# A change to a kernel

A Trainium2 kernel in raw Bass. Each change is traced through the code before it is run; then its result is given, and at the end why.

## The inputs

From the reference program:

~~~python
D_MODEL = 1024
BATCH = 1
SEQ = 512
DEPTH = 1
HEAD_DIM = 64
GROUP_WIDTH = D_MODEL // 4
MIX_WIDTH = 4 * GROUP_WIDTH
N_GROUP_HEADS = GROUP_WIDTH // HEAD_DIM
SHORT_CONV_K = 3
DSWA_CONFIGS = ((128, 1), (512, 4), (2048, 16))
POOL_WINDOWS = (2, 4, 8, 16)
POOL_GROUP = GROUP_WIDTH // len(POOL_WINDOWS)
ROPE_THETA = 500000.0
ROPE_DIM = HEAD_DIM // 4
Q_BLOCK = 128
MEM_LEN = 256
XA_HEADS = 4
XA_HEAD_DIM = D_MODEL // XA_HEADS
D_FF = ((8 * D_MODEL // 3 + 127) // 128) * 128
FFN_CONV_K = 3
RMS_EPS = 1e-6
NEG_INF = -1e30
FORGET_BIAS_INIT = 3.0
N_IN = 3 * GROUP_WIDTH + 3 * GROUP_WIDTH + 3 * GROUP_WIDTH + N_GROUP_HEADS + GROUP_WIDTH
DEPTH_2 = 2
N_A = DEPTH_2 // 2
N_B = DEPTH_2 - N_A
CHUNK = 128
D_GATE = D_MODEL
N_GROUPS = 8
GROUP_DIM = D_GATE // N_GROUPS
N_HEADS = 8
V_DIM = 2 * HEAD_DIM
QK_WIDTH = N_HEADS * 2 * HEAD_DIM
V_WIDTH = N_HEADS * V_DIM
D_FF_2 = int(math.ceil(8 * D_MODEL / 3 / 256) * 256)
EPS = 1e-6
_drawn_inputs = setup_inputs
def setup_inputs(seed=0):
    out = dict(first_inputs(seed))
    for name, value in second_inputs(seed + 1).items():
        if name != "x":
            out[name + "_2"] = value
    return out
def setup_inputs(seed=0):
    import zlib
    import numpy as np
    out = dict(_drawn_inputs(seed))
    spreads = {}
    factors = {'b_forget': 64.0,
     'pool_scale': 5.366,
     'g_xa': 8.0,
     'g_mem': 8.0,
     'g_ffn': 3.279,
     'b_norm_2': 3.349,
     'b_lambda_2': 5.808,
     'b_subln_2': 3.457}
    for name, (base, spread) in spreads.items():
        noise = np.random.default_rng([zlib.crc32(name.encode()), seed]).standard_normal(out[name].shape)
        drawn = base * np.exp(spread * noise) if base else spread * noise
        out[name] = __import__('jax').numpy.asarray(drawn.astype(out[name].dtype))
    for name, factor in factors.items():
        out[name] = (out[name] * factor).astype(out[name].dtype)
    return out
~~~

## The kernel

This version passes the check below. Parts that the changes do not touch are left out, as marked.

~~~python
import math
from contextlib import ExitStack
import numpy as np
import concourse.bass as bass
from concourse import mybir
F32 = mybir.dt.float32
F32R = mybir.dt.float32r
I32 = mybir.dt.int32
ALU = mybir.AluOpType
ACT = mybir.ActivationFunctionType
AX = mybir.AxisListType
P = 128
D = 1024
S = 512
KC = D // P
M = 256
MB = M // P
TB = S // P
HD = 64
FF = 2816
FC = FF // P
# ... lines 22 to 32 left out
ROPE_DIM = HD // 4
# ... lines 34 to 56 left out
def stored(u):
# ... lines 58 to 71 left out
CAT = {}
# ... lines 73 to 83 left out
def bass_two_blocks(nc, weights, x_cols, mem_cols, positions, params, consts, dil_table, head_rows, alibi_table, head_picks,
# ... lines 85 to 88 left out
    def stage(name, *signals):
        return {s: sem(f"{name}_{s}") for s in signals}
# ... lines 91 to 99 left out
    with ctx:
# ... lines 101 to 109 left out
        r_rows = sb("r_rows", [P, TB])
        rms_rows = sb("rms_rows", [P, TB])
# ... lines 112 to 118 left out
        r_cols = sb("r_cols", [P, S])
        squares = sb("squares", [P, 2, S])
        square_sum = sb("square_sum", [P, S])
# ... lines 122 to 137 left out
        memory = dict(
            sq=sb("mem_sq", [P, 2, M], F32, m_ctx), acc=sb("mem_acc", [P, M], F32, m_ctx),
            diagonal=sb("mem_diagonal", [P, M], F32, m_ctx), rms_rows=sb("mem_rms_rows", [P, MB], F32, m_ctx),
            r_cols=sb("mem_r_cols", [P, M], F32, m_ctx), r_rows=sb("mem_r_rows", [P, MB], F32, m_ctx))
# ... lines 142 to 185 left out
        xa.update(q=sb("xa_q", [P, KC, S], F32, c_ctx))
# ... lines 187 to 213 left out
        da["late"] = sb("da_late", [P, KC, S], F32R, late_ctx)
# ... lines 215 to 241 left out
        result = sb("result", [P, KC, S], F32, o_ctx)
        o_ctx.close()
        ps = ctx.enter_context(nc.psum_tensor("ps", [P, 8, S], F32))
        ident = con[:, CAT["ident"]:CAT["ident"] + P]
        ones = con[:, CAT["ones"]:CAT["ones"] + P]
        causal = con[:, CAT["causal"]:CAT["causal"] + P]
        def column(name, c=0, rows=slice(0, P)):
            return par[rows, bass.ds(AT[name] + c, 1)]
# ... lines 250 to 257 left out
        x_ready = sem("x_ready")
        xg_hi_ready = sem("xg_hi_ready")
        xg_ready = sem("xg_ready")
        sq_ready = sem("squares_ready")
        summed = sem("squares_summed")
        sums_ready = sem("square_sums_ready")
        rms_ready = sem("rms_ready")
# ... lines 265 to 268 left out
        w_in = stage("w_in", "evacuated", "v_ready")
        gate = stage("gate", "steps", "abs_exp", "c", "turned", "rows")
        rot = stage("rope", "steps", "trig", "swapped", "prod", "prod_cos", "done")
        small = stage("mixer", "steps", "conv", "pooled", "product", "hi")
        mix_ready = sem("mix_ready")
        a1 = stage("at1", "staged_hi", "staged", "v_staged", "scores", "least", "exps", "inv", "probs", "turned", "pt_hi", "pt",
                   "pv", "out_hi", "bias", "bias_steps")
        a2 = stage("at2", "staged_hi", "staged", "v_staged", "scores", "least", "exps", "inv", "probs", "turned", "pt_hi", "pt",
                   "pv", "out_hi", "out")
        a3 = stage("at3", "staged_hi", "staged", "v_staged", "scores", "least", "exps", "inv", "second", "weighed", "probs",
                   "turned", "pt_hi", "pt", "pv", "out", "bias", "sq", "summed", "rms", "spread", "normed", "out_hi",
                   "out_lo")
        lams = stage("lambda", "dots", "exps_done")
        mem = stage("mem", "hi", "lo", "sq", "summed", "sums", "rms", "r", "k_ready", "values", "v_ready")
        xqs = stage("xq", "ready")
        ffn_stages = {"up": stage("up", "scaled", "tapped", "steps", "gated", "product", "hid_hi", "hid", "zero"),
                      "gu": stage("gu", "scaled", "gated", "product", "hid_hi", "hid")}
        GATED = {"gu0": 0, "gu1": FC}
        a_in = stage("a_in", "scaled", "u", "v", "steps", "v_sq", "std", "normed", "v_hi", "v_lo",
                     "w", "w_hi", "w_lo", "first", "z_done", "z", "product", "hi", "ready")
        kv = stage("kv", "v", "qk", "xb_hi", "xb", "zero")
        proj_sums = sem("residual_sums")
        early = stage("early", "first", "added")
        EARLY = tuple(name for name, _ in UNITS if name.endswith("_early"))
# ... lines 293 to 302 stand in the diff
        IDLE_PRODUCTS = 13
        ROWS = {"mix": 0, "first": 1, "a": 2, "kv": 3}
        MIX_EARLY_BANKS = (3, 2, 4, 5, 4, 5, 4, 5)
        block = ctx.enter_context(nc.Block())
        @block.sync
        def _(sp):
            sp.dma_start(par[:], params).then_inc(loads["input"], 16)
            sp.dma_start(x[:, 0:2, :], x_cols[:, 0:2, :]).then_inc(loads["input"], 16)
            sp.dma_start(w_raw[:, 0, :], weights[0]).then_inc(w_loaded[0], 16)
            sp.dma_start(x[:, 2:KC // 2, :], x_cols[:, 2:KC // 2, :]).then_inc(loads["second"], 16)
            sp.dma_start(x[:, KC // 2:, :], x_cols[:, KC // 2:, :]).then_inc(loads["rest"], 16)
            sp.dma_start(w_raw[:, 1, :], weights[1]).then_inc(w_loaded[1], 16)
            def rows(u):
                sp.wait_ge(w_ready, u - 1)
                sp.dma_start(w_raw[:, u % 2, :], weights[stored(u)]).then_inc(w_loaded[u % 2], 16)
            def rows_of(u0, u1):
# ... lines 319 to 321 left out
                if u1 - u0 >= 4:
                    with sp.Fori(u0 // 2, u1 // 2) as i:
                        for s in range(2):
                            sp.wait_ge(w_ready, i * 2 + (s - 1))
                            sp.dma_start(w_raw[:, s, :], weights[bass.ds(i * 2 + s + stored(u0) - u0, 1), :, :].rearrange("u p n -> p (u n)")
# ... lines 327 to 330 left out
            def last_columns(u1):
                for f in range(LAST):
                    u = u1 - LAST + f
                    sp.wait_ge(w_ready, u - 1)
                    sp.dma_start(w_raw[:, u % 2, :].rearrange("p (k n) -> p k n", k=LAST),
                                 weights[stored(u1 - LAST):stored(u1 - LAST) + LAST, :, 2 * P * f:2 * P * (f + 1)].rearrange("k p n -> p k n")
                                 ).then_inc(w_loaded[u % 2], 16)
            def row_pairs(u0):
                for f in range(LAST):
                    u, k, half = u0 + f, 2 * (f // 2), slice(S * (f % 2), S * (f % 2 + 1))
                    sp.wait_ge(w_ready, u - 1)
                    sp.dma_start(w_raw[:, u % 2, :].rearrange("p (k n) -> p k n", k=2),
                                 weights[stored(u0) + k:stored(u0) + k + 2, :, half].rearrange("k p n -> p k n")
                                 ).then_inc(w_loaded[u % 2], 16)
            done = 2
            for name, n in UNITS:
                if name in RESIDUALS or name in EARLY:
                    rows_of(done, FIRST[name] + n - LAST)
                    if name == "xo_early":
                        row_pairs(FIRST[name])
                    else:
# ... lines 352 to 359 stand in the diff
        def _(pe):
            def product(to, wh, wl, xh, xl, start, stop):
                nc.tensor.matmul(to, wh, xh, start=start, stop=False)
                nc.tensor.matmul(to, wh, xl, start=False, stop=False)
                return nc.tensor.matmul(to, wl, xh, start=False, stop=stop)
            def tile(s, k):
                return w_hi[:, s, k * P:(k + 1) * P], w_lo[:, s, k * P:(k + 1) * P]
            def panel(u, i, to, hi, lo, chunks_ready=None, half_way=None):
# ... lines 368 to 371 left out
                for k in range(KC):
                    if k == KC // 2:
                        if u == 0:
                            pe.wait_ge(w_ready, 1)
                        if half_way is not None:
                            half_way()
                    if chunks_ready is not None:
# ... lines 379 to 382 left out
            def square_sums(norm, bank, rows_bank=None, sums=square_sum):
                pe.wait_ge(summed, KC * (NORM[norm] + 1))
                nc.tensor.matmul(ps[:, bank, :], ones, sums[:], start=True, stop=True).then_inc(sums_ready, 1)
                if rows_bank is not None:
                    for b in range(TB):
                        mm = nc.tensor.matmul(ps[:, rows_bank, b:b + 1], sums[:, b * P:(b + 1) * P],
                                              ones[:, 0:1], start=True, stop=True)
# ... lines 390 to 447 left out
            def hidden(name, norm, st, base):
# ... lines 449 to 454 left out
                pe.wait_ge(st["scaled"], before + 2)
                panel(u0 + 3, None, ps[:, base + 1, :], xg_hi, xg_lo)
                with pe.Fori(1, FC - 1) as i:
                    for s in range(2):
                        pe.wait_ge(st["scaled"], at(before + s + 1, i, 2))
# ... lines 460 to 563 left out
            def memory_half(t):
                m, half = t // 2, t % 2
# ... lines 566 to 570 left out
                        mm = nc.tensor.matmul(ps[:, 5, block_], ones, memory["diagonal"][:, block_], start=True, stop=True)
# ... lines 572 to 727 left out
            def spatial_group(g):
# ... lines 729 to 732 left out
                for b in range(TB):
                    if g == 0:
                        pe.wait_ge(a_in["v_lo"], b + 1)
                    bank, cols = 4 + 2 * (g % 2) + b // 2, b % 2 * 2 * P
# ... lines 737 to 741 left out
            for p in range(2, KC):
                pe.wait_ge(a_in["scaled"], p - 1)
# ... lines 744 to 763 left out
            pe.wait_ge(r_ready, NORM["kv"] + 1)
            pe.wait_ge(rows_ready, ROWS["kv"] + 1)
            pe.wait_ge(x_ready, KC * NORM["kv"])
# ... lines 767 to 792 left out
            def heads_turned(g, bank):
# ... lines 794 to 797 left out
                mm.then_inc(a3["spread"], 1)
            def head_spread(h, bank):
# ... lines 800 to 805 left out
                nc.tensor.matmul(ps[:, bank, :], pick, lo, start=False, stop=True).then_inc(a3["spread"], 1)
# ... lines 807 to 814 left out
            def diff_item(n):
# ... lines 816 to 840 left out
                def weigh(n):
                    s, pair = n // TB, n % TB // 2
# ... lines 843 to 878 left out
                if n in COLUMN_ITEMS:
                    output_column(COLUMN_ITEMS.index(n))
# ... lines 881 to 889 left out
            for h, bank in ((4, 1), (5, 2), (6, 0), (7, 1)):
                if h == 7:
                    pe.wait_ge(a3["normed"], 5)
                head_spread(h, bank)
            output_column(7)
            into_residual("bo", KC, 4, da["xb_hi"], da["xb_lo"], a3["out_lo"], lambda k: k + 1,
                          {0: (a3["pt"], 4 * N_DIFF), 2: (a3["out"], N_DIFF + 1), 3: (early["added"], ADDED["bo_early"] + KC - 1),
                           4: (a3["normed"], N_DIFF), 7: (early["added"], ADDED["bo_early"] + KC)}, LAST)
            st = ffn_stages["gu"]
            hidden("gu1", "ffn1", st, 4)
# ... lines 900 to 917 stand in the diff
                if u >= N_UNITS:
                    return
                act.wait_ge(w_loaded[u % 2], at(16 * (u // 2 + 1), i, 16))
                if u >= 2:
                    act.wait_ge(used, at(u - 1, i, 2))
                nc.scalar.activation(w_hi[:, u % 2, :], w_raw[:, u % 2, :], ACT.Copy).then_inc(w_hi_ready, 1)
            def norm_input(norm, gain, finals_only=False, first_split=None):
                n = NORM[norm]
                for c in range(KC):
                    act.wait_ge(x_ready, KC * (n - 1) + c + 1)
                    if not finals_only:
                        nc.scalar.activation(xg_hi[:, c, :], x[:, c, :], ACT.Copy, scale=column(gain, c)).then_inc(xg_hi_ready, 1)
                    k = KC * n + c
                    if first_split is not None and c % 2:
# ... lines 932 to 939 stand in the diff
                    act.wait_ge(a_in["first"], 4)
                    nc.scalar.activation(first["sums"][:], first["sums"][:], ACT.Sqrt, bias=column("eps"), scale=1.0 / D).then_inc(rms_ready, 1)
                    nc.scalar.activation(first["sums_rows"][:], first["sums_rows"][:], ACT.Sqrt, bias=column("eps"),
                                         scale=1.0 / D).then_inc(rows_rms_ready, 1)
                    return
# ... lines 945 to 950 stand in the diff
                if rows_bank is not None:
                    act.wait_ge(rows_sums_ready, ROWS[norm] + 1)
                nc.scalar.activation(square_sum[:], ps[:, bank, :], ACT.Sqrt, bias=column("eps"), scale=1.0 / D).then_inc(rms_ready, 1)
                if rows_bank is not None:
                    if ROWS[norm]:
                        act.wait_ge(rows_ready, ROWS[norm])
                    nc.scalar.activation(rms_rows[:], ps[:, rows_bank, 0:TB], ACT.Sqrt, bias=column("eps"),
                                         scale=1.0 / D).then_inc(rows_rms_ready, 1)
            def into_residual(name, n, norm, gain, done=0):
# ... lines 960 to 970 left out
                norm_input(norm, gain, gain is None, u0 + n - LAST + 2)
            act.wait_ge(small["steps"], 1)
            nc.scalar.activation(rope["win"][:, 0:16], rope["pad"][:, 0:16], ACT.Copy)
            act.wait_ge(loads["input"], 2 * 16)
            u0 = FIRST["w_in"]
            for c in range(KC):
# ... lines 977 to 980 left out
                nc.scalar.activation(xg_hi[:, c, :], x[:, c, :], ACT.Copy, scale=column("g_mix", c)).then_inc(xg_hi_ready, 1)
                if c == 0:
                    act.wait_ge(w_loaded[0], 16)
                    nc.scalar.activation(w_hi[:, 0, 0:S], w_raw[:, 0, 0:S], ACT.Copy).then_inc(first_half, 1)
                if c == 1:
                    nc.scalar.activation(w_hi[:, 0, S:], w_raw[:, 0, S:], ACT.Copy).then_inc(w_hi_ready, 1)
# ... lines 987 to 989 left out
            for c in range(KC):
# ... lines 991 to 994 left out
                nc.scalar.activation(squares[:, c % 2, :], x[:, c, :], ACT.Square).then_inc(sq_ready, 1)
# ... lines 996 to 1007 left out
            nc.scalar.activation(rope["g1"][0:N_FORGET, :], mix["proj"][0:N_FORGET, 0, :], ACT.Abs,
                                 bias=column("b_forget", 0, slice(0, N_FORGET))).then_inc(gate["abs_exp"], 1)
            act.wait_ge(gate["abs_exp"], 1)
            nc.scalar.activation(rope["g2"][0:N_FORGET, :], rope["g1"][0:N_FORGET, :], ACT.Exp, scale=-1.0).then_inc(gate["abs_exp"], 1)
# ... lines 1012 to 1019 left out
            for c in range(GC):
                act.wait_ge(small["conv"], c + 1)
                nc.scalar.activation(mix["hi"][:, c, :], mix["proj"][:, 1 + c, :], ACT.Copy).then_inc(small["hi"], 1)
            for c in range(GC):
                act.wait_ge(small["product"], c + 1)
                nc.scalar.activation(mix["hi"][:, GC + c, :], ps[:, c, :], ACT.Copy, scale=column("pool_scale", c)).then_inc(small["hi"], 1)
# ... lines 1026 to 1028 left out
            nc.scalar.activation(mix["nci"][:].rearrange("p b h -> p (b h)"), ps[:, 2, 0:TB * N_FORGET], ACT.Copy,
                                 scale=-1.0).then_inc(gate["rows"], 1)
            def gate_rows(h):
# ... lines 1032 to 1034 left out
                nc.scalar.activation(mix["proj"][:, 1 + h, :], ps[:, 6 + h % 2, :], ACT.Copy).then_inc(gate["rows"], 1)
# ... lines 1036 to 1040 left out
            act.dma_start(square_sum[:], mem_cols[:, 4:6, :].rearrange("p c t -> p (c t)")).then_inc(loads["later"], 16)
# ... lines 1042 to 1046 left out
            def stage_part(g, name, src, scale):
                to = at1[f"{name}{g % 2}"].rearrange("p (a n) -> p a n", a=src.shape[1])
                return nc.scalar.activation(to, src, ACT.Copy, scale=scale).then_inc(a1["staged_hi"], 1)
# ... lines 1050 to 1066 left out
            def hi(t):
# ... lines 1068 to 1071 left out
                nc.scalar.activation(turned_probs(t)[0][:, 0:w], ps[:, 2 + t % 2, 0:w], ACT.Copy).then_inc(a1["pt_hi"], 1)
            def output(g):
                act.wait_ge(a1["pv"], 8 * (g + 1))
                for h in range(2):
                    rows = slice(HD * h, HD * h + HD)
                    nc.scalar.activation(mix["hi"][rows, 4 + g, :], ps[0:HD, 4 + h, :], ACT.Copy).then_inc(a1["out_hi"], 1)
            def memory_in(c):
                if c == 0:
                    act.wait_ge(loads["later"], N_MEM * 16)
                nc.scalar.activation(mem_split(xg_hi, c), mem_input(c), ACT.Copy, scale=column("g_mem", c)).then_inc(mem["hi"], 1)
                if c >= 2:
                    act.wait_ge(mem["summed"], c - 1)
                nc.scalar.activation(memory["sq"][:, c % 2, :], mem_input(c), ACT.Square).then_inc(mem["sq"], 1)
            def memory_out(t):
                if t == 1:
                    act.wait_ge(mem["sums"], 1)
                    nc.scalar.activation(memory["rms_rows"][:], ps[:, 5, M:M + MB], ACT.Sqrt, bias=column("eps"),
                                         scale=1.0 / D).then_inc(mem["rms"], 1)
                if t == 2:
                    act.wait_ge(mem["sums"], 2)
                    nc.scalar.activation(memory["r_cols"][:], ps[:, 5, 0:M], ACT.Copy).then_inc(mem["rms"], 1)
                m = t // 2 - 1
                if t % 2 == 0 and 0 <= m < 2 * KC:
                    if m in (KC + 3, KC + 7):
                        h = (m - KC) // 4
                        act.wait_ge(mem["r"], 1)
                        for b in range(MB):
# ... lines 1099 to 1102 left out
                            nc.scalar.activation(xa["v"][:, b, h * S:(h + 1) * S], ps[:, 6 + b, :], ACT.Copy,
                                                 scale=memory["r_rows"][:, b:b + 1]).then_inc(mem["v_ready"], 1)
# ... lines 1105 to 1194 left out
            def conv_turn(i, first):
# ... lines 1196 to 1198 left out
                for s, (src, to) in enumerate(((ffn["ua"], ffn["ta"]), (ffn["ug"], ffn["tg"]))):
# ... lines 1200 to 1204 left out
                    nc.scalar.activation(to[:], src[:, 2:S + 2], ACT.Copy,
                                         scale=column("w_ffconv", at(2 * 2 * FC + s * FC, i, 1))).then_inc(st["tapped"], 1)
# ... lines 1207 to 1231 left out
            for h in range(2):
# ... lines 1233 to 1240 left out
                for b in range(TB):
                    bank = ((2, 3, 4, 5), (6, 7, 0, 1))[h][b]
                    nc.scalar.activation(sg["v"][:, b, h * S:(h + 1) * S], ps[:, bank, :], ACT.Gelu_apprx_tanh,
                                         scale=r_rows[:, b:b + 1], accum_out=sg["v_sum"][:, b, h:h + 1]).then_inc(a_in["v"], 1)
            u0 = FIRST["a_u"]
            def gelu(p):
                act.wait_ge(a_in["scaled"], p + 1)
                nc.scalar.activation(sg["u"][:, p, :], sg["u"][:, p, :], ACT.Gelu_apprx_tanh).then_inc(a_in["u"], 1)
            def v_hi(b):
                act.wait_ge(a_in["normed"], b + 1)
                nc.scalar.activation(sg["v_hi"][:, b, :], sg["v"][:, b, :], ACT.Copy).then_inc(a_in["v_hi"], 1)
            def product_hi(g):
                act.wait_ge(a_in["product"], g + 1)
                nc.scalar.activation(sg["hi"][:, g, :], sg["u"][:, g, :], ACT.Copy).then_inc(a_in["hi"], 1)
            for b in range(TB):
                act.wait_ge(a_in["steps"], 2)
                nc.scalar.activation(sg["hi"][:, 2 * b:2 * b + 2, :], sg["v"][:, b, :].rearrange("p (a n) -> p a n", a=2),
                                     ACT.Square, bias=sg["mean"][:, b:b + 1], accum_out=sg["v_sq"][:, b:b + 1]).then_inc(a_in["v_sq"], 1)
# ... lines 1259 to 1261 left out
            nc.scalar.activation(sg["std"][:], sg["v_sq"][:], ACT.Sqrt, bias=column("eps"), scale=1.0 / D).then_inc(a_in["std"], 1)
# ... lines 1263 to 1276 left out
            def swiglu(name, norm, base):
# ... lines 1278 to 1280 left out
                def turn(i, first):
                    act.wait_ge(st["scaled"], at(2 * done + 1, i, 2))
# ... lines 1283 to 1287 left out
                    nc.scalar.activation(ffn["hi"][:, bass.ds(at(0, i, 1), 1), :].rearrange("p a n -> p (a n)"), ffn["h"][:],
                                         ACT.Copy).then_inc(st["hid_hi"], 1)
# ... lines 1290 to 1299 left out
            for h in range(2):
                for u in range(u0 + 4 * h + 2 * (h == 0), u0 + 4 * h + 4):
                    split(u + 2)
                    if h:
                        for c in range(2 * (u - u0 - 4), 2 * (u - u0 - 4) + 2):
                            nc.scalar.activation(da["xb_hi"][:, c, :], x[:, c, :], ACT.Copy,
                                                 scale=column("b_norm", c)).then_inc(kv["xb_hi"], 1)
                act.wait_ge(used, u0 + 4 * h + 4)
                act.wait_ge(rows_ready, ROWS["kv"] + 1)
                for b in range(TB):
                    bank = ((2, 3, 4, 5), (6, 7, 0, 1))[h][b]
                    nc.scalar.activation(da["v"][:, b, h * S:(h + 1) * S], ps[:, bank, :], ACT.Copy,
                                         scale=r_rows[:, b:b + 1]).then_inc(kv["v"], 1)
# ... lines 1313 to 1315 left out
            def diff_item(n):
                def hi(n):
# ... lines 1318 to 1322 left out
                    nc.scalar.activation(turned_pair(s, b // 2)[0][:, 0:b + 1, b % 2, :],
                                         ps[:, 4 + n % 2, 0:w].rearrange("p (j n) -> p j n", n=P), ACT.Copy).then_inc(a3["pt_hi"], 1)
# ... lines 1325 to 1331 left out
                def second(n):
# ... lines 1333 to 1335 left out
                    nc.scalar.activation(at3["e"][:, k, 0:w], at3["e"][:, k, 0:w], ACT.Copy,
                                         scale=at3["second"][:, k:k + 1]).then_inc(a3["weighed"], 1)
                def output(h):
                    act.wait_ge(a3["pv"], 2 * (h + 1))
                    nc.scalar.activation(da["o"][:, h, :], ps[:, 6, :], ACT.Copy).then_inc(a3["out"], 1)
# ... lines 1341 to 1350 left out
                if n == 8:
                    act.wait_ge(r_ready, NORM["kv"] + 1)
                    act.dma_start(square_sum[0:4, :], head_picks[0:4, 0:4 * P]).then_inc(loads["later"], 16)
                if n >= 11 and n % TB == 3:
                    head_square(n // TB - 2)
                if n == 24:
                    act.wait_ge(kv["qk"], 2 * N_DIFF - 1)
                    act.wait_ge(loads["later"], (N_MEM + N_SPATIAL_TABLES + 2) * 16)
                    nc.scalar.activation(head_picks_r, square_sum[0:4, :], ACT.Copy).then_inc(a3["rms"], 1)
# ... lines 1360 to 1373 left out
            def head_square(h):
# ... lines 1375 to 1378 left out
                nc.scalar.activation(head_squares(h), da["o"][:, h, :].rearrange("p (b t) -> p b t", b=TB),
                                     ACT.Square).then_inc(a3["sq"], 1)
            def heads_rms(g):
                act.wait_ge(a3["summed"], 4 * (g + 1))
                nc.scalar.activation(head_r[:, 16 * g:16 * g + 16], ps[:, 2, 16 * g:16 * g + 16], ACT.Sqrt, bias=column("eps"),
                                     scale=1.0 / P).then_inc(a3["rms"], 1)
            def heads_hi(g):
                act.wait_ge(a3["spread"], 5 * g + 1)
                nc.scalar.activation(token_rows(g)[0], ps[0:4, 3 if g == 0 else 0, :], ACT.Copy).then_inc(a3["rms"], 1)
            def head_hi(h):
                act.wait_ge(a3["normed"], h + 1)
                nc.scalar.activation(da["xb_hi"][:, h, :], da["o"][:, h, :], ACT.Copy).then_inc(a3["out_hi"], 1)
# ... lines 1391 to 1395 left out
            heads_hi(1)
            for h in range(4, N_DIFF):
                head_hi(h)
            split(FIRST["bo"] + 1)
            into_residual("bo", LAST, "ffn1", "ffn_norm1")
# ... lines 1401 to 1406 stand in the diff
                if u >= N_UNITS:
                    return
                dve.wait_ge(w_hi_ready, at(u + 1, i, 2))
                nc.vector.tensor_tensor(w_lo[:, u % 2, :], w_raw[:, u % 2, :], w_hi[:, u % 2, :].bitcast(F32),
                                        ALU.subtract).then_inc(w_ready, 1)
            def gained(norm, gain, c):
                dve.wait_ge(xg_hi_ready, KC * SPLIT[norm] + c + 1)
                nc.vector.scalar_tensor_tensor(out=xg_lo[:, c, :], in0=x[:, c, :], scalar=column(gain, c),
                                               in1=xg_hi[:, c, :].bitcast(F32), op0=ALU.mult,
                                               op1=ALU.subtract).then_inc(xg_ready, 1)
            def norm_r(norm, rows=False):
                n = NORM[norm]
                dve.wait_ge(rms_ready, n + 1)
                nc.vector.reciprocal(r_cols[:], square_sum[:]).then_inc(r_ready, 1)
                if rows:
                    dve.wait_ge(rows_rms_ready, ROWS[norm] + 1)
                    nc.vector.reciprocal(r_rows[:], rms_rows[:]).then_inc(rows_ready, 1)
                dve.wait_ge(r_ready, n + 1)
            def scaled(to, bank, signal, cols=S, r=None):
                return nc.vector.tensor_tensor(to, ps[:, bank, 0:cols], r_cols[:] if r is None else r,
# ... lines 1427 to 1429 left out
            def into_residual(name, n, norm, gain, bank0, done=0):
# ... lines 1431 to 1440 left out
                    split(u0 + n - LAST)
                    split(u0 + n - LAST + 1)
                for j in range(KC):
                    if j % 2:
# ... lines 1445 to 1452 stand in the diff
                        split(u0 + n - LAST + 2 + j // 2)
                if gain is not None:
                    gained(norm, gain, KC - 1)
                split(u0 + n + 1)
            def early_sum(name, j, bank):
# ... lines 1458 to 1461 left out
                nc.vector.tensor_tensor(x[:, j, :], ps[:, bank, :], x[:, j, :], ALU.add).then_inc(early["added"], 1)
            nc.vector.memset(squares[:, 0, 0:2 * P], 0.0).then_inc(idle, 1)
            for c in range(KC):
# ... lines 1465 to 1477 left out
                gained("mix", "g_mix", c)
# ... lines 1479 to 1481 left out
            for h in range(2):
                a, b = (lam_in[:, (2 * h + k) * HD:(2 * h + k + 1) * HD] for k in range(2))
                nc.vector.tensor_tensor_reduce(a, a, b, 1.0, 0.0, ALU.mult, ALU.add, lam_dot[:, h:h + 1]).then_inc(lams["dots"], 1)
            nc.vector.tensor_tensor(par[:, AT["a_gain"]:AT["a_gain"] + KC], par[:, AT["g_first"]:AT["g_first"] + KC],
                                    par[:, AT["a_norm"]:AT["a_norm"] + KC], ALU.mult).then_inc(lams["dots"], 1)
            nc.vector.tensor_scalar(subln[:], column("b_subln"), 1.0 - LAMBDA_INIT, None, ALU.mult).then_inc(lams["dots"], 1)
# ... lines 1488 to 1518 left out
            nc.vector.tensor_scalar(lam[:], lam_exp[:, 0:1], lam_exp[:, 1:2], LAMBDA_INIT, ALU.subtract,
                                    ALU.add).then_inc(lams["exps_done"], 1)
            counted[0] = 0
            g1, g2, g3, g4 = (t[0:N_FORGET, :] for t in (rope["g1"], rope["g2"], rope["g3"], rope["g4"]))
            def gate_steps(p):
# ... lines 1524 to 1544 left out
                if p == 7:
                    nc.vector.tensor_tensor_scan(mix["c_rows"][0:N_FORGET, :], g3, g2, 0.0, ALU.mult, ALU.add).then_inc(gate["c"], 1)
# ... lines 1547 to 1553 left out
            for c in range(4):
# ... lines 1555 to 1564 left out
                nc.vector.tensor_tensor(pc, pc, rope["prod"][:], ALU.add).then_inc(rot["done"], 1)
# ... lines 1566 to 1642 left out
                        nc.vector.tensor_scalar(memory["diagonal"][:, b * P:(b + 1) * P], ident, memory["r_rows"][:, b:b + 1], None,
                                                ALU.mult).then_inc(mem["r"], 1)
# ... lines 1645 to 1824 left out
                nc.vector.tensor_tensor(to_rows[:], to_rows[:] if k else ps[:, 1, 0:TB], first["r_rows"][:],
                                        ALU.mult).then_inc(a_in["first"], 1)
# ... lines 1827 to 1905 left out
            for c in range(KC):
                nc.vector.scalar_tensor_tensor(out=x[:, c, :], in0=x[:, c, :], scalar=column("g_first", c), in1=first["r"][:],
                                               op0=ALU.mult, op1=ALU.mult).then_inc(x_ready, 1)
            dve.wait_ge(x_ready, KC * NORM["a"])
            into_residual("a_out", KC, "ffn0", "ffn_norm0", 0, 1)
            def swiglu(name, norm, base):
# ... lines 1912 to 1915 left out
                def turn(i, first):
# ... lines 1917 to 1922 left out
                    dve.wait_ge(st["scaled"], at(2 * done + 2, i, 2))
# ... lines 1924 to 1959 left out
            def diff_item(n):
                def least(n):
# ... lines 1962 to 1969 left out
                    for h in range(2):
                        k = 2 * (n % DIFF_SLOTS) + h
                        dve.wait_ge(a3["scores"], 2 * n + h + 1)
                        nc.vector.tensor_tensor_reduce(at3["e"][:, k, 0:w], ps[:, h, 0:w],
                                                       da["bias"][:, s % 2, S - P - b * P:S - P - b * P + w], 1.0, FAR,
                                                       ALU.add, ALU.min, at3["least"][:, k:k + 1]).then_inc(a3["least"], 1)
                def inverse(n):
                    k = 2 * (n % DIFF_SLOTS)
                    dve.wait_ge(a3["exps"], 2 * n + 2)
                    nc.vector.reciprocal(at3["inv"][:, k:k + 2], at3["sums"][:, k:k + 2]).then_inc(a3["inv"], 1)
# ... lines 1980 to 2029 left out
            def heads_inverse(g):
                dve.wait_ge(a3["rms"], 4 * g + 2)
                i = 16 * g
                nc.vector.reciprocal(head_r[:, 32 + i:48 + i], head_r[:, i:i + 16]).then_inc(a3["rms"], 1)
# ... lines 2034 to 2037 left out
            def head_normed(h, bank):
                dve.wait_ge(a3["spread"], 5 * (h // 4) + h % 4 + 2)
                nc.vector.scalar_tensor_tensor(out=da["o"][:, h, :], in0=da["o"][:, h, :], scalar=subln[:, 0:1],
                                               in1=ps[:, bank, :], op0=ALU.mult, op1=ALU.mult).then_inc(a3["normed"], 1)
# ... lines 2042 to 2060 left out
            head_lo(6)
            output_column(7)
            head_lo(7)
            split(FIRST["bo"] + 1)
            dve.wait_ge(early["added"], ADDED["bo_early"] + KC)
# ... lines 2066 to 2079 stand in the diff
        def _(pool):
            def sum_squares(norm, sums=square_sum):
                n = NORM[norm]
                for c in range(KC):
                    k = KC * n + c
                    pool.wait_ge(sq_ready, k + 1)
                    if c == 0:
                        nc.gpsimd.tensor_copy(sums[:], squares[:, 0, :]).then_inc(summed, 1)
                    else:
                        pool.wait_ge(summed, k)
                        nc.gpsimd.tensor_tensor(sums[:], sums[:], squares[:, c % 2, :], ALU.add).then_inc(summed, 1)
# ... lines 2091 to 2136 left out
            for c in range(KC):
# ... lines 2138 to 2140 left out
                else:
                    pool.wait_ge(mem["summed"], c)
                    nc.gpsimd.tensor_tensor(memory["acc"][:], memory["acc"][:], memory["sq"][:, c % 2, :], ALU.add).then_inc(mem["summed"], 1)
            pool.wait_ge(gate["rows"], 1 + N_FORGET)
            with pool.Fori(0, GC) as c:
                for m in range(8):
# ... lines 2147 to 2150 left out
                    nc.gpsimd.tensor_tensor(to, mix["proj"][:, bass.ds(1 + h + c * 2, 1), 0:w].rearrange("p a n -> p (a n)"),
                                            mix["nci"][:, b, bass.ds(h + c * 2, 1)].to_broadcast([P, w]), ALU.add).then_inc(a1["bias_steps"], 1)
                    pool.wait_ge(a1["bias_steps"], at(m + 1, c, 8))
                    to = mix["proj"][:, 5 + m % 2, w - P:w]
                    nc.gpsimd.tensor_tensor(to, to, causal, ALU.add).then_inc(a1["bias"], 1)
# ... lines 2156 to 2163 left out
            def parts_of(set_, n_split, c, *parts):
                for k, (name, src) in enumerate(parts):
                    n = src.shape[1]
                    hi, lo = (at3[f"{name}{half}{set_}"][:].rearrange("p (a n) -> p a n", a=n) for half in ("hi", "lo"))
                    nc.gpsimd.tensor_tensor(hi, src, da["zero"][:].unsqueeze(2).to_broadcast(src.shape),
                                            ALU.add).then_inc(a3["staged_hi"], 1)
# ... lines 2170 to 2174 left out
            def stage_qk(s, c):
                first_pair = c is None
                if not first_pair:
                    pool.wait_ge(a3["scores"], at(8 * (s - 1), c, 16))
                for k, name in enumerate(("k", "q")):
                    if k:
                        if not first_pair:
                            pool.wait_ge(a3["least"], at(8 * (s - 1), c, 16))
                        nc.gpsimd.tensor_tensor(da["bias"][:, s, :], da["alibi"][:], column("slopes", at(s, c, 2)).to_broadcast([P, BAND]),
# ... lines 2184 to 2187 left out
            def stage_v(s, c, base, n_split):
                if c is not None or base + s >= 2:
# ... lines 2190 to 2193 left out
            stage_qk(1, None)
            stage_v(0, None, 0, 4)
            with pool.Fori(1, N_DIFF // 2) as c:
                for s in range(2):
                    stage_qk(s, c)
# ... lines 2199 to 2208 stand in the diff
    return w.reshape(k // P, P, n // P, P).transpose(2, 1, 0, 3).reshape(n // P, P, -1)
def _rows(w, per_unit):
    k, n = w.shape
    return w.reshape(k // P // per_unit, per_unit, P, n).transpose(0, 2, 1, 3).reshape(-1, P, per_unit * n)
def _halves(w):
# ... lines 2214 to 2221 left out
def _constants():
    con = np.zeros((P, N_CONSTS), np.float32)
    eye = np.eye(P, dtype=np.float32)
    con[:, CAT["ident"]:CAT["ident"] + P] = eye
    con[:, CAT["ones"]:CAT["ones"] + P] = 1.0
    perm = np.zeros((P, P), np.float32)
    half = ROPE_DIM // 2
    for h in range(P // HD):
        for f in range(half):
            perm[h * HD + f + half, h * HD + f] = -1.0
            perm[h * HD + f, h * HD + f + half] = 1.0
# ... lines 2233 to 2254 left out
def _lay_out(i):
# ... lines 2256 to 2287 left out
    half = ROPE_DIM // 2
# ... lines 2289 to 2321 left out
~~~

## The check

Each version is built for the chip and then run in the instruction-level simulator with its race detector on. The run must end, and the outputs must be finite and agree with the reference within bounds. A version can fail by a data race, a semaphore race, a deadlock, NaN or inf, wrong values, a read of memory that it has not written, or a refusal by the build. The simulator fills memory that was never written with NaN and refuses most reads of bytes that still belong to an earlier tile. The race detector takes semaphore waits and drains, with what follows from them, as order. Queue order serves between TensorE's matmuls and transposes, except in the row-tile case below; on another engine it does not order a compute instruction's write after an earlier compute instruction's read, whatever the distance. It also counts as data races, when nothing orders them, two engines on one PSUM bank and 32-partition quadrant, reads included; two matmuls from different row tiles of one tiling mode into one bank and quadrant; and two Pool instructions in which different Q7 cores both read or both write the same 16 partitions, the cores being counted from each operand's start partition. A wait on an engine's compute instruction covers its earlier compute instructions. Most reads of SBUF or PSUM bytes last written under another tensor's name are refused, padding included.

## Change 1, to the kernel above

~~~diff
--- before.py
+++ after.py
@@ -293,10 +293,12 @@
         ADDED = {"w_out_early": 0, "xo_early": KC, "bo_early": 3 * KC}
         FIRSTS = {"w_out_early": 0, "xo_early": KC // 2, "bo_early": 2 * KC}
         RESIDUALS = ("w_out", "xo", "down", "a_out", "down0", "bo", "down1")
-        finals = stage("final", "pairs", "r_rows", "diagonal", "spread", "scaled", "stored")
+        finals = stage("final", "pairs", "r_rows", "diagonal", "spread", "scaled", "stored", "copied", "late")
         NORM = {"mix": 0, "xa": 1, "ffn": 2, "first": 3, "a": 4, "ffn0": 5, "kv": 6, "ffn1": 7, "final": 8}
         SPLIT = {"mix": 0, "xa": 1, "ffn": 2, "first": 3, "ffn0": 4, "kv": 5, "ffn1": 6}
-        final = dict(squares=result, diagonal=square_sum[:])
+        POOL_RESULTS = (0, 1)
+        HALF = (slice(0, S // 2), slice(S // 2, S))
+        final = dict(squares=result, diagonal=square_sum[:], gained=squares, copy=r_cols[:])
         FINAL_BANKS = [(6 + b) % 8 for b in range(TB)]
         OPENING_BANKS = (0, 1, 4, 5, 6)
         OPENING = len(OPENING_BANKS)
@@ -352,8 +354,8 @@
                         last_columns(FIRST[name] + n)
                     done = FIRST[name] + n
             rows_of(done, N_UNITS)
-            for c in range(KC):
-                sp.wait_ge(finals["scaled"], c + 1)
+            for c in range(len(POOL_RESULTS), KC):
+                sp.wait_ge(finals["scaled"], c + 1 - len(POOL_RESULTS))
                 sp.dma_start(out[:, c, :], result[:, c, :]).then_inc(finals["stored"], 16)
             sp.wait_ge(finals["stored"], 16 * KC)
         @block.tensor
@@ -900,18 +902,26 @@
             into_residual("down1", FC, 6, ffn["hi"], ffn["lo"], st["hid"], lambda k: FC + k + 1,
                           {0: (r_ready, NORM["ffn1"] + 1), 6: (st["scaled"], 4 * FC - 1), 7: (st["scaled"], 4 * FC)})
             pe.wait_ge(x_ready, KC * (NORM["final"] - 1) + TB)
-            for c in range(0, KC, 2):
-                pe.wait_ge(finals["pairs"], c // 2 + 1)
+            pe.wait_ge(finals["pairs"], KC - 2)
+            for b in range(TB):
+                nc.tensor.matmul(ps[:, FINAL_BANKS[b], 0:1], final["squares"][:, 0, b * P:(b + 1) * P], ones[:, 0:1],
+                                 start=True, stop=False)
+            for b in range(TB):
+                if b % 2 == 0:
+                    pe.wait_ge(sq_ready, KC * (NORM["final"] + 1) + b // 2)
+                mm = nc.tensor.matmul(ps[:, FINAL_BANKS[b], 0:1], final["squares"][:, KC - 1, b * P:(b + 1) * P], ones[:, 0:1],
+                                      start=False, stop=True)
+                if b % 2:
+                    mm.then_inc(sums_ready, 1)
+            pe.wait_ge(x_ready, KC * NORM["final"] + 1)
+            for _ in range(4):
+                nc.tensor.matmul(ps[:, 3, 0:P], ident, ident, start=True, stop=True)
+            for bank in (2, 3):
                 for b in range(TB):
-                    mm = nc.tensor.matmul(ps[:, FINAL_BANKS[b], 0:1], final["squares"][:, c, b * P:(b + 1) * P], ones[:, 0:1],
-                                          start=c == 0, stop=c == KC - 2)
-            mm.then_inc(sums_ready, 1)
-            pe.wait_ge(x_ready, KC * NORM["final"])
-            for b in range(TB):
-                pe.wait_ge(finals["diagonal"], b + 1)
-                mm = nc.tensor.matmul(ps[:, 2, b * P:(b + 1) * P], ones, final["diagonal"][:, b * P:(b + 1) * P],
-                                      start=True, stop=True)
-            mm.then_inc(finals["spread"], 1)
+                    pe.wait_ge(finals["diagonal"], b + 1)
+                    mm = nc.tensor.matmul(ps[:, bank, b * P:(b + 1) * P], ones, final["diagonal"][:, b * P:(b + 1) * P],
+                                          start=True, stop=True)
+                mm.then_inc(finals["spread"], 1)
         @block.scalar
         def _(act):
             def split(u, i=None):
@@ -932,8 +942,18 @@
                         split(first_split + c // 2)
                     if k >= 2 and not finals_only:
                         act.wait_ge(summed, k - 1)
+                    if finals_only and c == KC - 1:
+                        for half in range(2):
+                            if half:
+                                act.wait_ge(x_ready, KC * n + 1)
+                            nc.scalar.activation(final["squares"][:, c, HALF[half]], x[:, c, HALF[half]],
+                                                 ACT.Square).then_inc(sq_ready, 1)
+                        continue
                     to = final["squares"][:, c, :] if finals_only else squares[:, c % 2, :]
                     nc.scalar.activation(to, x[:, c, :], ACT.Square).then_inc(sq_ready, 1)
+                    if finals_only and c in POOL_RESULTS:
+                        nc.scalar.activation(final["gained"][:, POOL_RESULTS.index(c), :], x[:, c, :], ACT.Copy,
+                                             scale=column("g_final", c)).then_inc(finals["copied"], 1)
             def norm_rms(norm, bank=None, rows_bank=None):
                 n = NORM[norm]
                 if norm == "a":
@@ -945,6 +965,8 @@
                 act.wait_ge(sums_ready, n + 1)
                 if norm == "final":
                     for b in range(0, TB, 2):
+                        if b:
+                            act.wait_ge(sums_ready, n + 2)
                         sums = ps[:, FINAL_BANKS[b]:FINAL_BANKS[b] + 2, 0:1].rearrange("p b n -> p (b n)")
                         nc.scalar.activation(rms_rows[:, b:b + 2], sums, ACT.Sqrt, bias=column("eps"), scale=1.0 / D).then_inc(rms_ready, 1)
                     return
@@ -1401,6 +1423,11 @@
             swiglu("gu1", "ffn1", 4)
             into_residual("down1", FC, "final", None)
             norm_rms("final")
+            act.wait_ge(finals["spread"], 2)
+            nc.scalar.activation(final["copy"], ps[:, 3, :], ACT.Copy).then_inc(finals["copied"], 1)
+            for k, c in enumerate(POOL_RESULTS):
+                act.wait_ge(finals["late"], k + 1)
+                act.dma_start(out[:, c, :], result[:, c, :]).then_inc(finals["stored"], 16)
         @block.vector
         def _(dve):
             def split(u, i=None):
@@ -1445,8 +1472,9 @@
                         dve.wait_ge(used, u0 + n - LAST + j // 2 + 1)
                     else:
                         dve.wait_ge(proj_sums, KC // 2 * RESIDUALS.index(name) + j // 2 + 1)
-                    nc.vector.tensor_tensor(x[:, j, :], ps[:, (bank0 + j) % 8, :], x[:, j, :],
-                                            ALU.add).then_inc(x_ready, 1)
+                    for part in HALF if gain is None and j == KC - 1 else (slice(0, S),):
+                        nc.vector.tensor_tensor(x[:, j, part], ps[:, (bank0 + j) % 8, part], x[:, j, part],
+                                                ALU.add).then_inc(x_ready, 1)
                     if j and gain is not None:
                         gained(norm, gain, j - 1)
                     if j % 2 and j < KC - 1:
@@ -2066,14 +2094,15 @@
             into_residual("bo", LAST, "ffn1", "ffn_norm1", 4)
             swiglu("gu1", "ffn1", 4)
             into_residual("down1", FC, "final", None, 6)
-            dve.wait_ge(rms_ready, NORM["final"] + TB // 2)
-            nc.vector.reciprocal(r_rows[:], rms_rows[:]).then_inc(finals["r_rows"], 1)
-            dve.wait_ge(finals["r_rows"], 1)
-            for b in range(TB):
-                nc.vector.tensor_scalar(final["diagonal"][:, b * P:(b + 1) * P], ident, r_rows[:, b:b + 1], None,
-                                        ALU.mult).then_inc(finals["diagonal"], 1)
+            for pair in range(TB // 2):
+                dve.wait_ge(rms_ready, NORM["final"] + pair + 1)
+                nc.vector.reciprocal(r_rows[:, 2 * pair:2 * pair + 2], rms_rows[:, 2 * pair:2 * pair + 2]).then_inc(finals["r_rows"], 1)
+                dve.wait_ge(finals["r_rows"], pair + 1)
+                for b in (2 * pair, 2 * pair + 1):
+                    nc.vector.tensor_scalar(final["diagonal"][:, b * P:(b + 1) * P], ident, r_rows[:, b:b + 1], None,
+                                            ALU.mult).then_inc(finals["diagonal"], 1)
             dve.wait_ge(finals["spread"], 1)
-            for c in range(KC):
+            for c in range(len(POOL_RESULTS), KC):
                 nc.vector.scalar_tensor_tensor(out=result[:, c, :], in0=x[:, c, :], scalar=column("g_final", c), in1=ps[:, 2, :],
                                                op0=ALU.mult, op1=ALU.mult).then_inc(finals["scaled"], 1)
         @block.gpsimd
@@ -2199,10 +2228,15 @@
                     stage_v(s - 1, c, 0, 3 * s + 1)
             stage_v(1, None, N_DIFF - 2, 3 * N_DIFF - 1)
             sum_squares("ffn1")
-            for c in range(0, KC, 2):
-                pool.wait_ge(sq_ready, KC * NORM["final"] + c + 2)
-                pair = final["squares"][:, c, :]
-                nc.gpsimd.tensor_tensor(pair, pair, final["squares"][:, c + 1, :], ALU.add).then_inc(finals["pairs"], 1)
+            for c in range(1, KC - 1):
+                pool.wait_ge(sq_ready, KC * NORM["final"] + c + 1)
+                if c > 1:
+                    pool.wait_ge(finals["pairs"], c - 1)
+                total = final["squares"][:, 0, :]
+                nc.gpsimd.tensor_tensor(total, total, final["squares"][:, c, :], ALU.add).then_inc(finals["pairs"], 1)
+            pool.wait_ge(finals["copied"], len(POOL_RESULTS) + 1)
+            for k, c in enumerate(POOL_RESULTS):
+                nc.gpsimd.tensor_tensor(result[:, c, :], final["gained"][:, k, :], final["copy"], ALU.mult).then_inc(finals["late"], 1)
     return nc
 def _tiles(w):
     k, n = w.shape
~~~

### Trace

1. Hunks.
- H1: new semaphores `copied`, `late`; `POOL_RESULTS = (0, 1)`; `HALF` = 0:256, 256:512; `gained=squares`, `copy=r_cols[:]`.
- H2: SP stores chunks 2..7 on `scaled` c-1.
- H3: PE sums `result` chunks 0 and 7 into banks 6, 7, 0, 1; two `sums_ready` increments; four dummy matmuls into bank 3; spread into banks 2 and 3.
- H4: ACT squares chunk 7 in halves; writes `gained` for c = 0, 1.
- H5: second `sums_ready` wait.
- H6: ACT copies bank 3 into `r_cols`, stores chunks 0, 1.
- H7: DVE adds chunk 7 in halves, one extra `x_ready`.
- H8: reciprocal per pair; DVE scales chunks 2..7.
- H9: Pool chains chunks 1..6 into chunk 0, then writes `result` 0, 1.

2. Counts. NORM["final"] = 8. `x_ready` starts at 56 (ACT waits `KC*(n-1)+c+1` = 57..64). Chunk j gives 57+j for j = 0..6, the halves of chunk 7 give 64 and 65. ACT waits 64 for the first half and `KC * n + 1` = 65 for the second, which match. `sq_ready` starts at 64: c = 0..6 give 65..71, the halves 72 and 73. PE waits `72 + b // 2` at b = 0 and 2: 72 covers columns 0:256 (b = 0, 1), 73 covers 256:512 (b = 2, 3). Pool waits `64 + c + 1` = 66..71, covering chunk c and, on the same engine, chunk 0. `pairs` reaches 6 = `KC - 2`. `sums_ready` goes 8 to 9 (b = 1) and 10 (b = 3); ACT waits n+1 = 9, n+2 = 10. `rms_ready` 9, 10 meet DVE's `8 + pair + 1`. `spread` 1, 2; `copied` 2 + 1 = 3; `late` 2; `scaled` 6 with SP waits 1..6; `stored` (6 + 2) × 16 = 128. Every wait is reachable, each compute semaphore has one incrementing engine, and `stored` is waited only at its full total.

3. Which residual bank does chunk j occupy? `(6 + j) % 8`: j0→6, j1→7, j2→0, j3→1, j4→2, j5→3, j6→4, j7→5. The first matmuls into banks 6, 7, 0, 1 follow `x_ready` 60, so DVE has finished j = 0..3. The DVE halves read bank 5, which no new matmul writes. The dummy matmuls and the spread follow `x_ready` 65, covering j4 (bank 2) and j5 (bank 3). The residual's own matmuls into those banks precede in PE queue order.

4. Accumulation: each b has its own bank, `start=True` on chunk 0's total, then `start=False` on chunk 7. The Trainium skill, "PSUM — Partial Sum Buffer", states that a first matmul clears the bits only of its own bank, so the four open groups do not disturb each other. The sum is chunks 0..6 from Pool plus chunk 7, all eight. In bank 3 every matmul has `start=True`; the dummy result in columns 0:128 is overwritten by b = 0, and the four blocks fill 0:512, clearing bits and not data.

5. Does ACT read a bank PE is writing? The first Sqrt reads banks 6, 7 after `sums_ready` 9, attached to b = 1's closing matmul; matmuls complete in order, and PE then writes only banks 0, 1, 3, 2. The second Sqrt reads banks 0:2 after 10. DVE's earlier reads of those banks are ordered through PE's wait on 60. DVE reads bank 2 after `spread` 1 while PE writes bank 3; ACT reads bank 3 after `spread` 2 while DVE reads bank 2. Different banks throughout.

6. `rms_rows` and `r_rows`. Pair 0 uses columns 0:2, pair 1 columns 2:4, so ACT's second write and DVE's first read are disjoint. `dve.wait_ge(finals["r_rows"], pair + 1)` orders the pointer-scalar read after the reciprocal. The second reciprocal writes 2:4 while the earlier `tensor_scalar` ops read columns 0 and 1. The `diagonal` (`square_sum`) writes follow `rms_ready` 9, hence `sums_ready` 9, a PE instruction later than ffn1's sums matmul; DVE's ffn1 reciprocal read of `square_sum` is closed by `dve.wait_ge(r_ready, n + 1)` in `norm_r`.

7. `gained` in `squares`: who read it last? Pool's `sum_squares("ffn1")`, last add giving `summed` = 64. PE's `square_sums` waits `summed` ≥ 8 × (7 + 1) = 64; the call in `hidden` is left out, but ACT's ffn1 rms needs `sums_ready` 8 from it. DVE's `x_ready` 57 follows `proj_sums` from later PE work, and ACT waits 57 before writing `gained[0]`. The write is ordered. ACT's earlier writes of `squares` were waited on by Pool in the same chain. Pool reads `gained` after `copied` 3.

8. `copy` in `r_cols`: the last readers are DVE's `scaled` in gu1. ACT's copy waits `spread` 2, which follows `diagonal` 4 from DVE, covering DVE's earlier instructions. The copy writes all [128, 512] under the name `r_cols` before Pool reads it. Pool's operands are all SBUF fp32, starting at partition 0, legal for GpSimd.

9. Pool chain on `result[:, 0]`. Each add with c > 1 waits `pairs` c-1, closing the read-after-write. PE reads the total after `pairs` 6.

10. Pool's late writes. `result[:, 0]` was read by PE's first group and written by Pool; `result[:, 1]` was read by Pool's add at c = 1. Is the same-engine write-after-read ordered? Pool waits `copied` 3 ← ACT waited `spread` 2 ← PE waited `pairs` 6 and completed its reads of chunk 0. Both are covered. The two late products have no wait between them; they write different chunks and both read `r_cols`, with all operands starting at partition 0, so each core keeps its own 16 partitions and the cross-core rule is not met.

11. DVE's writes of `result[:, 2..7]` follow `spread` 1, behind `pairs` 6 (Pool's reads of 2..6) and PE's reads of chunk 7; ACT's squares into them are covered by `sq_ready` 73. ACT's reads of `x` and DVE's final reads of `x` are read against read. DVE's two halves touch disjoint columns of `x[:, 7]`.

12. Stores. ACT issues chunks 0, 1 after `late` 1, 2; SP issues 2..7 to disjoint DRAM. Two HWDGE queues increment `stored`; SP waits only for 128, which requires all eight. ACT already issues DMAs on `loads["later"]`, and the Trainium skill, "DMA: Bandwidth & Descriptors", names SP and ACT as the HWDGE pair. Whether the builder objects to one semaphore fed by two queues, the Trainium skill does not say.

13. Values: chunks 0, 1 are (x·g)·r, the same product as DVE's `scalar_tensor_tensor`, with bank 3 equal to bank 2. No cycle: ACT's copy needs DVE's diagonals, which need only ACT's earlier Sqrts.

14. Forecast. No fault was found on the printed lines. The riskiest new access is ACT's write of `final["gained"]` over `squares`, closed through PE's `pe.wait_ge(summed, ...)` and the `x_ready` 57 wait; next is Pool's overwrite of `result[:, 0:2]`, closed by `pool.wait_ge(finals["copied"], 3)`. The shared `stored` semaphore is a smaller risk. The version is expected to pass.

Verdict before the run: it passes the check (chance of passing: 80 in 100).

### Result

The version passed the check. It also gave the right result on a Trainium2 chip.

## Why change 1 passed

A near version failed with a data race:

~~~text
PsumBankConflict: PSUM bank conflict (core 0): Activation READ(ps) and the earlier DVE READ(ps) both use PSUM bank 2, partitions 0-31, and nothing orders them: the earlier instruction is DVE instruction #1577 and engine Activation is only synchronized with DVE instructions through #1571.
[cut]
~~~

From that version to this one:

~~~diff
--- before.py
+++ after.py
@@ -917,9 +917,10 @@
             for _ in range(4):
                 nc.tensor.matmul(ps[:, 3, 0:P], ident, ident, start=True, stop=True)
-            for b in range(TB):
-                pe.wait_ge(finals["diagonal"], b + 1)
-                mm = nc.tensor.matmul(ps[:, 2, b * P:(b + 1) * P], ones, final["diagonal"][:, b * P:(b + 1) * P],
-                                      start=True, stop=True)
-            mm.then_inc(finals["spread"], 1)
+            for bank in (2, 3):
+                for b in range(TB):
+                    pe.wait_ge(finals["diagonal"], b + 1)
+                    mm = nc.tensor.matmul(ps[:, bank, b * P:(b + 1) * P], ones, final["diagonal"][:, b * P:(b + 1) * P],
+                                          start=True, stop=True)
+                mm.then_inc(finals["spread"], 1)
         @block.scalar
         def _(act):
@@ -1423,6 +1424,6 @@
             into_residual("down1", FC, "final", None)
             norm_rms("final")
-            act.wait_ge(finals["spread"], 1)
-            nc.scalar.activation(final["copy"], ps[:, 2, :], ACT.Copy).then_inc(finals["copied"], 1)
+            act.wait_ge(finals["spread"], 2)
+            nc.scalar.activation(final["copy"], ps[:, 3, :], ACT.Copy).then_inc(finals["copied"], 1)
             for k, c in enumerate(POOL_RESULTS):
                 act.wait_ge(finals["late"], k + 1)
~~~

The tightest place is the end of the final norm, where two engines need the spread 1/rms row at once. DVE runs six `scalar_tensor_tensor` ops with `in1=ps[:, 2, :]` after `dve.wait_ge(finals["spread"], 1)`, and ACT copies the same values into `final["copy"]` for Pool, which has no PSUM access.

The deciding rule comes from the Trainium skill, "PSUM — Partial Sum Buffer": two engines on one bank and quadrant at once collide, reads against reads included, and the readers mostly get wrong data. The check counts the same, and the message agrees.

In the near version both engines waited on `spread` 1 and both read bank 2. The message names "Activation READ(ps)" against "DVE READ(ps)" on bank 2, partitions 0-31, with ACT synchronized only through DVE #1571 and the read at #1577. The pair is likely the `final["copy"]` activation and a DVE scaling op. Before the change DVE alone read bank 2 there.

This version writes the spread twice, `for bank in (2, 3):`, and ACT reads `ps[:, 3, :]`. `act.wait_ge(finals["spread"], 2)` orders that read after PE's last write to bank 3. DVE's earlier read of bank 3 (chunk 5, `x_ready` 62) is covered by PE's wait for 65. No chip run of the near version is shown.

The trace in hindsight. Step 5 decided it: "ACT reads bank 3 after `spread` 2 while DVE reads bank 2". Step 14 ranked the `gained` write and Pool's overwrite as riskiest, not this bank split, which is where the near version broke.

The result settles step 12's doubt: `stored`, fed from the SP and ACT queues and waited at 128, built and ran. Step 7 rested on the left-out call of `square_sums` in `hidden` and on left-out `proj_sums` increments. Step 8 rested on left-out gu1 lines for the last readers of `r_cols`. Step 2's starting counts (56, 64, 8) were inferred from the waits of the passing code.

To carry over. When a change gives a PSUM result a second reading engine, list bank and quadrant for every pair of ACT, DVE and PE accesses that can overlap, read against read included. Both engines waiting on the same producer semaphore does not order them; a wait between them does, and a separate bank removes the need for that order.
